# A change to a kernel

A Trainium2 kernel in raw Bass. Each change is traced through the code before it is run; then its result is given, and at the end why.

## The inputs

From the reference program:

~~~python
D_MODEL = 1024
BATCH = 1
SEQ = 1024
DEPTH = 2
DEC_BATCH = 8
DEC_SEQ = 1
PAST_LEN = 8192
PAGE_SIZE = 128
N_EVEN = (DEPTH + 1) // 2
N_ODD = DEPTH // 2
CHUNK = 64
EPS = 1e-6
NEG = -1e30
A_HEADS = 4
A_DK = 128
A_DV = 128
CONV_W = 4
A_QK = A_HEADS * A_DK
A_V = A_HEADS * A_DV
A_CONV_CH = 2 * A_QK + A_V
B_HEADS = 4
B_DK = 128
B_DV = 128
B_QK = B_HEADS * B_DK
B_V = B_HEADS * B_DV
ROPE_BASE = 10000.0
IN_A = A_CONV_CH + 2 * A_HEADS + A_V + 2 * B_QK + 2 * B_V
MIX_A = A_V + B_V
C_HEADS = 4
C_DK = 128
C_DV = 256
C_QK = C_HEADS * C_DK
C_V = C_HEADS * C_DV
IN_C = 2 * C_QK + 2 * C_V + 2 * C_HEADS
D_FF = 4 * D_MODEL
kernel_name = 'hybrid_gdn_retention_mlstm_step'
~~~

The reference program's inputs, by name, type and shape:

~~~text
x_prompt: float32 [1, 1024, 1024]
x_sample: float32 [8, 1, 1024]
state_conv_a: float32 [1, 8, 3, 1536]
state_delta_a: float32 [1, 8, 4, 128, 128]
state_ret_b: float32 [1, 8, 4, 128, 128]
state_mlstm_C: float32 [1, 8, 4, 128, 256]
state_mlstm_n: float32 [1, 8, 4, 128]
state_mlstm_m: float32 [1, 8, 4]
norm_mix_a: float32 [1, 1024]
w_in_a: float32 [1, 1024, 4104]
w_conv_a: float32 [1, 4, 1536]
a_log: float32 [1, 4]
dt_bias: float32 [1, 4]
gdn_gain: float32 [1, 128]
ret_gain: float32 [1, 128]
w_out_a: float32 [1, 1024, 1024]
norm_mix_c: float32 [1, 1024]
w_in_c: float32 [1, 1024, 3080]
b_gate_c: float32 [1, 8]
mlstm_gain: float32 [1, 256]
w_out_c: float32 [1, 1024, 1024]
norm_ffn: float32 [2, 1024]
w_up: float32 [2, 1024, 4096]
w_down: float32 [2, 4096, 1024]
final_gain: float32 [1024]
~~~

## The kernel

This version passes the check below. Parts that the changes do not touch are left out, as marked.

~~~python
from contextlib import ExitStack, contextmanager
import numpy as np
import concourse.bass as bass
from concourse import mybir
ALU = mybir.AluOpType
ACT = mybir.ActivationFunctionType
F32 = mybir.dt.float32
F32R = mybir.dt.float32r
P = 128
D_MODEL = 1024
SEQ = 1024
NB = 8
TOK = SEQ + NB
NT = 3
TT = TOK // NT
KC = D_MODEL // P
HEADS = 4
DK = 128
C = 128
NC_ = SEQ // C
LEVELS = 7
CONV_W = 4
D_FF = 4096
GROUPS = D_FF // D_MODEL
EPS = 1e-6
PAST_LEN = 8192
ROPE_BASE = 10000.0
QSCALE = DK ** -0.5
T_AB = 1
T_OUTA = T_AB + 2 * HEADS * 4
T_MLP0 = T_OUTA + KC + 1
T_GC = T_MLP0 + GROUPS * 2 * KC
T_C = T_GC + 1
T_OUTC = T_C + HEADS * 6
T_MLP1 = T_OUTC + KC + 1
TILES = T_MLP1 + GROUPS * 2 * KC
KTAIL = (1, 2)
PARTIAL = ((3, 0, 1, 2), (4, 5, 2, 3))
ORDER = ((4, 3, 0, 5, 1, 6, 2, 7), (0, 4, 5, 1, 2, 6, 3, 7))
IN_TURN = tuple(range(KC))
DELTA_FILL = {"start": 7, "conv q": 13, "conv k": 12, "conv v": 11, "norm": 3, "operands": 6, "invert": 2,
              "level": 0, "block": 0, "scan": 1, "state": 1, "residual": 1, "values": 1, "sample": 2, "rows": 3,
              "output": 4, "outer": 3}
RETENTION_FILL = {"gate": 5, "rope q": 10, "rope k": 10, "operands": 8, "scan": 8,
                  "state": 4, "sample": 4, "rows": 5, "outer": 6, "output": 8}
MLSTM_FILL = {"start": 7, "gate 0": 8, "gate 1": 8, "operands": 6, "scan": 8,
              "state": 5, "den": 6, "sample": 6, "rows": 9, "output": 14, "outer": 8}
SHORT_STEPS = ("sample", "rows")
MLSTM_LAST_FILL = {"start": 4, "gate 0": 4, "gate 1": 4, "operands": 4, "scan": 4,
                   "state": 3, "den": 3, "sample": 3, "rows": 7, "outer": 4, "output": 10}
V_GAIN = {"mix_a": 0, "ffn0": 8, "mix_c": 16, "ffn1": 24, "final": 32}
V_GDN, V_RET, V_ML = 40, 41, 42
V_DTB, V_ALOG, V_BI, V_BF = 44, 45, 46, 47
V_CONV = 48
V_M0 = V_CONV + 48
V_N0 = V_M0 + NB
V_HIST = V_N0 + HEADS * NB
V_ALL = V_HIST + 12 * 3 * NB
K_ID, K_ONE, K_CAUS = 0, P, 2 * P
K_RG = 3 * P
K_RK = K_RG + 8
K_ALL = K_RK + 4
class Tally:
    def __init__(self, eng, step):
        self.eng, self.step = eng, step
        self.n, self.names, self.last = {}, {}, None
        self.i, self.per = None, {}
    def _value(self, key):
        value = self.n[key]
        if self.i is not None and self.per.get(key):
            value = self.i * self.per[key] + value
        return value
    def made(self, sem):
        key = sem.name
        self.n[key] = self.n.get(key, 0) + 1
        self.last = (sem, key)
        self.at = self._value(key)
        return sem, 1
    def stepped(self):
        return self.made(self.step)
    def settle(self):
        self.eng.wait_ge(self.last[0], self.at)
    def awaited(self, sem, by=1):
        key = "w " + sem.name
        self.n[key] = self.n.get(key, 0) + by
        return sem, self._value(key)
    @contextmanager
    def loop(self, count, per):
        start = dict(self.n)
        with self.eng.Fori(0, count) as i:
            self.i, self.per = i, per
            yield i
            self.i, self.per = None, {}
        for key, value in self.n.items():
            turn = value - start.get(key, 0)
            assert turn == per.get(key, 0), (key, turn, per.get(key, 0))
            self.n[key] = start.get(key, 0) + count * turn
        if self.last:
            self.at = self.n[self.last[1]]
def build(nc, io):
    with ExitStack() as ctx:
        def sem(name):
            return ctx.enter_context(nc.semaphore(name))
        base = (nc.sbuf_base + 31) // 32 * 32
        cursor = [base]
        def place(name, shape, dtype=F32, at=None):
            size = int(np.prod(shape[1:])) * 4
            if at is None:
                at = cursor[0]
                cursor[0] += (size + 31) // 32 * 32
            return nc.alloc_sbuf_tensor_at(name, list(shape), dtype, offset=at)
        R = TOK * 4
        raw = [place(f"w_raw{s}", [P, KC, P]) for s in range(2)]
        w_hi = [place(f"w_hi{s}", [P, KC, P], F32R) for s in range(2)]
        w_lo = [place(f"w_lo{s}", [P, KC, P], F32R) for s in range(2)]
# ... lines 116 to 121 left out
        H = place("h", [P, KC, TOK])
        MIX = place("mix", [P, KC, TOK], at=h_at)
        extra = cursor[0]
        SSQ = place("ssq", [P, TOK])
        SQT = place("sq_third", [P, TOK])
        consts = place("consts", [P, K_ALL])
        vec = place("vec", [P, V_ALL])
# ... lines 129 to 132 left out
        S = place("state", [P, 2 * P + 1])
# ... lines 134 to 159 left out
        PJ = ctx.enter_context(nc.psum_tensor("proj", [P, NT, 512], F32))
        MB = [ctx.enter_context(nc.psum_tensor(f"bank{b}", [P, 512], F32)) for b in range(5)]
        w_loaded = [sem("w_loaded0"), sem("w_loaded1")]
        w_hi_done, w_split = sem("w_hi_done"), sem("w_split")
        proj_full, proj_drained = sem("proj_full"), sem("proj_drained")
        x_ready = sem("x_ready")
        mix_hi, h_added, rows_stored = sem("mix_hi"), sem("h_added"), sem("rows_stored")
        sq_made, ssq_added, rbc_ready = sem("sq_made"), sem("ssq_added"), sem("rbc_ready")
        consts_in, h_in = sem("consts_in"), [sem(f"h_in{i}") for i in range(KC)]
        h_spilled, mask_in, bconst_in = sem("h_spilled"), sem("mask_in"), sem("bconst_in")
        state_in, state_final, stored = sem("state_in"), sem("state_final"), sem("stored")
        dve_step, act_step = sem("dve_step"), sem("act_step")
        setup_done = sem("setup_done")
        to_act, to_dve, to_pe = sem("to_act"), sem("to_dve"), sem("to_pe")
        act_to_pe = sem("act_to_pe")
        y_done = sem("y_done")
        full = {r: [sem(f"full_{r}{b}") for b in range(5)] for r in ("dve", "act")}
        drained = {r: [sem(f"drained_{r}{b}") for b in range(5)] for r in ("dve", "act")}
        def third(a, tt):
            return a[:, tt * TT:(tt + 1) * TT]
        def chunk(a, c, n=1):
            return a[:, c * C:(c + n) * C]
        def rep(a, n):
            return a.unsqueeze(1).broadcast_to([a.shape[0], n, a.shape[1]])
        def spread(a, m):
            return a.unsqueeze(2).broadcast_to([a.shape[0], a.shape[1], m])
        def every_other(a, lv, which):
            return a.rearrange("p (n two b) -> p n two b", two=2, b=1 << lv)[:, :, which, :]
        def cut(a, n):
            return a.rearrange("p (n m) -> p n m", n=n)
        XR = {"mix0": 24, "xg1": 48, "hid0": 72, "xg2": 168, "mix1": 192, "xg3": 216, "hid1": 240}
        block = ctx.enter_context(nc.Block())
        @block.sync
        def _(sp):
            for t in range(2):
                sp.dma_start(raw[t][:], io["w_all"][t]).then_inc(w_loaded[t], 16)
            with sp.Fori(0, TILES // 2 - 1) as i:
                for s in range(2):
                    sp.wait_ge(w_split, 2 * i + s + 1)
                    sp.dma_start(raw[s][:], io["w_all"][2 * i + 2 + s]).then_inc(w_loaded[s], 16)
        @block.gpsimd
        def _(pool):
            def split(s, loads, done, free):
                pool.wait_ge(w_loaded[s], loads)
                if free is not None:
                    pool.wait_ge(proj_full, free)
                nc.gpsimd.tensor_tensor(w_hi[s][:], raw[s][:], rep(ones, KC), ALU.mult).then_inc(w_hi_done, 1)
                pool.wait_ge(w_hi_done, done)
                nc.gpsimd.tensor_tensor(w_lo[s][:], raw[s][:], w_hi[s][:].bitcast(F32),
                                        ALU.subtract).then_inc(w_split, 1)
            pool.wait_ge(consts_in, 32)
            for s in range(2):
                split(s, 16, s + 1, None)
            with pool.Fori(0, TILES // 2 - 1) as i:
                for s in range(2):
                    split(s, 16 * i + 32, 2 * i + s + 3, 6 * i + 3 * s + 3)
        @block.tensor
        def _(pe):
            n = Tally(pe, None)
            owner = [None] * 5
            def claim(b, reader):
                if owner[b]:
                    pe.wait_ge(drained[owner[b]][b], n.n["f" + owner[b] + str(b)])
                owner[b] = reader
            def publish(ins, b):
                key = "f" + owner[b] + str(b)
                n.n[key] = n.n.get(key, 0) + 1
                ins.then_inc(full[owner[b]][b], 1)
            def tile(t, slot, X, ready=None, first=False, order=IN_TURN, thirds=None):
                for _ in tile_steps(t, slot, X, ready, first, order, thirds):
                    pass
            def tile_steps(t, slot, X, ready=None, first=False, order=IN_TURN, thirds=None):
                hi, lo = X
                pe.wait_ge(w_split, t + 1)
                for tt in range(NT):
                    if thirds:
                        pe.wait_ge(x_ready, thirds[tt])
                    if not first:
                        pe.wait_ge(proj_drained, 3 * t + tt - 2)
                    for at, k in enumerate(order):
                        if ready is not None:
                            pe.wait_ge(x_ready, ready + 3 * at + tt + 1)
                        for j, (w, x) in enumerate(((w_hi, hi), (w_hi, lo), (w_lo, hi))):
                            last = nc.tensor.matmul(PJ[:, tt, 0:TT], w[slot][:, k, :],
                                                    x[:, k, tt * TT:(tt + 1) * TT],
                                                    start=(at == 0 and j == 0),
                                                    stop=(at == len(order) - 1 and j == 2))
                        if at == len(order) - 1:
                            last.then_inc(proj_full, 1)
                        yield
            def norm_finish(number):
                pe.wait_ge(ssq_added, 21 * (number + 1))
                for tt in range(NT):
                    claim(tt, "act")
                    publish(nc.tensor.matmul(MB[tt][:, 0:TT], ones, third(SSQ, tt), start=True, stop=True), tt)
            def over_partitions(lhs, src, reader):
                for tt in range(NT):
                    claim(tt, reader)
                    publish(nc.tensor.matmul(MB[tt][:, 0:TT], lhs, third(src, tt), start=True, stop=True), tt)
            def per_chunk(b, reader, half, f):
                claim(b, reader)
                for q in range(4):
                    last = f(MB[b][:, q * C:(q + 1) * C], 4 * half + q)
                publish(last, b)
            def turned(b, reader, src, half):
                per_chunk(b, reader, half, lambda o, c: nc.tensor.transpose(o, chunk(src, c), ident))
            def mm(o, l, r, start=True, stop=True):
                return nc.tensor.matmul(o, l, r, start=start, stop=stop)
            def sel(row, rows):
                return consts[0:rows, K_ID + row:K_ID + row + 1].broadcast_to([rows, P])
            def sample_outer(values):
                pe.wait_ge(*n.awaited(to_pe))
                claim(4, "dve")
                nc.tensor.transpose(MB[4][0:NB, 0:P], small[:, 0:NB], ident)
                for j, v in enumerate(values):
                    last = nc.tensor.transpose(MB[4][0:NB, (j + 1) * P:(j + 2) * P], v, ident)
                publish(last, 4)
            def mixer_ab(s, h, delta):
# ... lines 278 to 362 left out
            def mixer_c(s, h):
# ... lines 364 to 425 left out
                for j in range(2):
                    yield "outer"
                    pe.wait_ge(*n.awaited(to_pe))
                    for half in range(2):
                        b = (3, 0)[half]
                        claim(b, "dve")
                        publish(mm(MB[b][:], krow[0:NB, :], s[13][0:NB, half * 512:(half + 1) * 512]), b)
            def out_partial(layer, t0, X, ready):
                pe.wait_ge(proj_drained, 3 * t0 + 3)
                pe.sem_inc(proj_full, 3)
                for j in range(4):
                    t = t0 + 1 + j
                    yield from tile_steps(t, t % 2, X, ready if j == 0 else None,
                                          order=IN_TURN[:KC - KTAIL[layer]])
            def out_rest(layer, t0, X, ready):
                hi, lo = X
                thi, tlo = tail_w[layer]
                t, kt = t0 + 5, KTAIL[layer]
                split = [ready + 3 * (KC - kt) + kt * (tt + 1) for tt in range(NT)]
                for chunk_ in ORDER[layer]:
# ... lines 446 to 450 left out
                    for tt in range(NT):
# ... lines 452 to 457 left out
                        publish(last, tt)
            def mlp(t0, X, Y, ready, hid, order):
                with n.loop(GROUPS - 1, {}) as g:
                    for k in range(KC):
                        tile(t0 + 16 * g + k, (t0 + k) % 2, X, ready if k == 0 else None, order=order)
                    for k in range(KC):
                        tile(t0 + 16 * g + 8 + k, (t0 + k) % 2, Y, hid + 24 * g if k == 0 else None)
                g = GROUPS - 1
                for k in range(KC):
                    tile(t0 + 16 * g + k, (t0 + k) % 2, X)
                for k in range(KC):
                    tile(t0 + 16 * g + 8 + k, (t0 + k) % 2, Y, hid + 24 * g if k == 0 else None)
            def rows_turned(rows, count):
                pe.wait_ge(*n.awaited(to_pe))
                for half in range(2):
                    claim(half, "dve")
                    for q in range(4):
                        last = nc.tensor.transpose(MB[half][:, q * count:(q + 1) * count],
                                                   rows[0:count, (4 * half + q) * C:(4 * half + q + 1) * C],
                                                   consts[0:count, K_ID:K_ID + count])
                    publish(last, half)
            def projections(t0, count, X):
                for t in range(t0, t0 + count):
                    yield from tile_steps(t, t % 2, X)
            def weave(mixer, following, fill):
                for place in mixer:
                    for _ in range(fill[place]):
                        next(following, None)
                for _ in following:
                    pass
            XA, XB = ops
            pe.wait_ge(setup_done, 1)
            pe.wait_ge(consts_in, 32)
            tile(0, 0, XA, 0, first=True)
            norm_finish(0)
            for _ in projections(T_AB, 4, XA):
                pass
            rows_turned(rows_a, 36)
            for u in range(2 * HEADS):
                mixer = mixer_ab(slots[0], u % HEADS, u < HEADS)
                following = (projections(T_AB + 4 * u + 4, 4, XA) if u < 2 * HEADS - 1
                             else out_partial(0, T_OUTA, XA, XR["mix0"]))
                weave(mixer, following, DELTA_FILL if u < HEADS else RETENTION_FILL)
            out_rest(0, T_OUTA, XA, XR["mix0"])
            norm_finish(1)
            mlp(T_MLP0, XB, XA, XR["xg1"], XR["hid0"], ORDER[0])
            tile(T_GC, T_GC % 2, XB, XR["xg2"])
            norm_finish(2)
            for _ in projections(T_C, 6, XB):
                pass
            rows_turned(rows_c, 100)
            for u in range(HEADS):
                following = (projections(T_C + 6 * u + 6, 6, XB) if u < HEADS - 1
                             else out_partial(1, T_OUTC, XB, XR["mix1"]))
                weave(mixer_c(slots[1], u), following, MLSTM_FILL if u < HEADS - 1 else MLSTM_LAST_FILL)
            out_rest(1, T_OUTC, XB, XR["mix1"])
            norm_finish(3)
            mlp(T_MLP1, XA, XB, XR["xg3"], XR["hid1"], ORDER[1])
            norm_finish(4)
        @block.vector
        def _(v):
            n = Tally(v, dve_step)
            tt_, ts_, stt = nc.vector.tensor_tensor, nc.vector.tensor_scalar, nc.vector.scalar_tensor_tensor
            def take(b):
                v.wait_ge(*n.awaited(full["dve"][b]))
                return MB[b]
            def done(b):
                return n.made(drained["dve"][b])
            def step(ins):
                ins.then_inc(*n.stepped())
                n.settle()
            def tell(sem):
                n.settle()
                v.sem_inc(*n.made(sem))
            def drain(t, tt, f):
                v.wait_ge(proj_full, 3 * t + tt + 1)
                f(PJ[:, tt, 0:TT], tt).then_inc(proj_drained, 1)
            def vcol(k):
                return vec[:, k:k + 1]
            def norm_chunk(c, at, tt, number, gain, X, hi_by_act=False):
                hh = H[:, c, tt * TT:(tt + 1) * TT]
                if hi_by_act:
                    v.wait_ge(*n.awaited(sq_made))
                if X is not None:
                    hi, lo = (x[:, c, tt * TT:(tt + 1) * TT] for x in X)
                    if not hi_by_act:
                        step(ts_(hi, hh, vcol(gain + c), None, ALU.mult))
                    stt(lo, hh, vcol(gain + c), hi.bitcast(F32), ALU.mult, ALU.subtract).then_inc(x_ready, 1)
                if not hi_by_act:
                    v.wait_ge(*n.awaited(sq_made))
                if at:
                    tt_(third(SSQ, tt), third(SSQ, tt), third(SQT, tt), ALU.add).then_inc(ssq_added, 1)
                    v.wait_ge(ssq_added, 21 * number + 3 * (at - 1) + tt + 1)
            def project(t, dst, scale=None):
                for _ in project_steps(t, dst, scale):
                    pass
            def project_steps(t, dst, scale=None):
                def f(ps, tt):
                    if scale is None:
                        return tt_(third(dst, tt), ps, third(rbc, tt), ALU.mult)
                    return stt(third(dst, tt), ps, scale, third(rbc, tt), ALU.mult, ALU.mult)
                for tt in range(NT):
                    drain(t, tt, f)
                    yield
            def projections(s, t0, u, count):
                order = (3, 0, 1, 2) if count == 4 else (4, 5, 2, 3, 0, 1)
                for j in range(count):
                    yield from project_steps(t0 + count * u + j, s[order[j]], QSCALE if (count, order[j]) == (6, 1) else None)
            def weave(mixer, following, fill, per=KC):
                steps = thirds = 0
                for place in mixer:
                    steps += fill[place]
                    if place not in SHORT_STEPS:
                        for _ in range(steps // per - thirds):
                            next(following, None)
                        thirds = steps // per
                for _ in following:
                    pass
            def all_drained(t):
                v.wait_ge(proj_drained, 3 * t + 3)
            def residual(t, c, at, number, gain, X):
                for tt in range(NT):
                    hh = H[:, c, tt * TT:(tt + 1) * TT]
                    drain(t, tt, lambda ps, tt: tt_(hh, hh, ps, ALU.add))
                    v.wait_ge(proj_drained, 3 * t + tt + 1)
                    norm_chunk(c, at, tt, number, gain, X)
            def out_start(layer, t0, X):
                for c in range(KC - KTAIL[layer]):
                    v.wait_ge(*n.awaited(mix_hi))
                    for tt in range(NT):
                        hi, lo = (x[:, c, tt * TT:(tt + 1) * TT] for x in X)
                        tt_(lo, MIX[:, c, tt * TT:(tt + 1) * TT], hi.bitcast(F32), ALU.subtract).then_inc(x_ready, 1)
                    if c == 0:
                        v.wait_ge(w_split, t0 + 1)
                        m = 4 * KTAIL[layer]
                        for dst, src in zip(tail_w[layer], (w_hi, w_lo)):
# ... lines 594 to 596 left out
            def out_partial(s, layer, t0):
                for j in range(4):
                    dst = s[PARTIAL[layer][j]]
                    for tt in range(NT):
                        drain(t0 + 1 + j, tt, lambda ps, tt: nc.vector.tensor_copy(third(dst, tt), ps))
                        yield
            def out_rest(s, layer, t0, number, gain, X, loads):
                t = t0 + 5
                before = None
                for at, c in enumerate(ORDER[layer]):
                    v.wait_ge(h_in[c], 16 * loads)
                    for tt in range(NT):
                        hh = H[:, c, tt * TT:(tt + 1) * TT]
                        if c not in PARTIAL[layer]:
                            drain(t, tt, lambda ps, tt: tt_(hh, hh, ps, ALU.add))
                        else:
                            ps, part = take(tt), third(s[c], tt)
                            tt_(part, part, ps[:, 0:TT], ALU.add).then_inc(*done(tt))
                            n.settle()
                            tt_(hh, hh, part, ALU.add).then_inc(*n.made(h_added))
                        if before:
                            norm_chunk(*before, number, gain, X, hi_by_act=True)
# ... lines 619 to 621 left out
            def mix_split(X, layer, tt):
                if tt >= 0:
                    for c in range(KC - KTAIL[layer], KC):
                        hi, lo = (x[:, c, tt * TT:(tt + 1) * TT] for x in X)
                        m = MIX[:, c, tt * TT:(tt + 1) * TT]
                        v.wait_ge(*n.awaited(mix_hi))
                        tt_(lo, m, hi.bitcast(F32), ALU.subtract).then_inc(x_ready, 1)
            def sample_outer(vm, j):
                step(tt_(cut(vm[0:NB, 0:NB * P], NB), rep(vrow[0:NB, j * P:(j + 1) * P], NB),
                         spread(consts[0:NB, K_ID:K_ID + NB], P), ALU.mult))
            def mixer_ab(s, h, delta, unit):
                def gate():
                    v.wait_ge(*n.awaited(to_dve))
                    step(stt(MIX[:, unit, :], s[16][:], 1.0, s[3][:], ALU.add, ALU.mult))
                def conv(x):
# ... lines 637 to 640 left out
                    for i in range(3):
                        sh = 3 - i
                        hist = vec[:, V_HIST + (3 * blk + i) * NB:V_HIST + (3 * blk + i + 1) * NB]
                        stt(dst[:, SEQ:TOK], hist, vcol(w + i), dst[:, SEQ:TOK], ALU.mult, ALU.add).then_inc(*n.stepped())
                        step(stt(dst[:, sh:SEQ], src[:, 0:SEQ - sh], vcol(w + i), dst[:, sh:SEQ], ALU.mult, ALU.add))
                    nc.vector.tensor_copy(convo[:, blk, 0:3], src[:, SEQ - 3:SEQ])
# ... lines 647 to 649 left out
                def silu(x):
                    v.wait_ge(*n.awaited(to_dve))
                    return stt(s[4 + x][:], (s[10], s[12], s[13])[x][:], 1.0, s[4 + x][:], ALU.add, ALU.mult)
                if delta:
# ... lines 654 to 656 left out
                    for tt in range(NT):
                        ps = take(tt)
                        nc.vector.tensor_copy(third(s[7], tt), ps[:, 0:TT]).then_inc(*done(tt))
                    n.settle()
                    for c in range(NC_):
# ... lines 662 to 701 left out
                for half in range(2):
# ... lines 703 to 707 left out
                    else:
                        ts_(chunk(s[16], 4 * half, 4), ps[:], consts[:, K_RK + h:K_RK + h + 1], None, ALU.mult).then_inc(*done(half))
                for half in range(2):
                    ps = take(2 + half)
# ... lines 712 to 724 left out
                if delta:
                    Pm, Dm, E = s[11], s[14], s[15]
                    def even_blocks(a, lv):
                        return cut(a, 4).rearrange("p q (n two b) -> p q n two b", two=2, b=1 << lv)[:, :, :, 0, :]
                    def cut_free(a, n):
                        return a[:, :, 0].rearrange("p (q m) -> p q m", q=n)
# ... lines 731 to 750 left out
                    for lv in range(1, LEVELS):
# ... lines 752 to 758 left out
                        for half in range(2):
                            if lv < LEVELS - 1:
                                b = (2, 4)[half]
                                ps = take(b)
                                d = every_other(chunk(Dm, 4 * half, 4), lv, 0)
                                tt_(d, d, every_other(ps[:], lv, 0), ALU.subtract).then_inc(*done(b))
                            b = (3, half)[half]
                            ps = take(b)
                            e = every_other(chunk(E, 4 * half, 4), lv, 1)
                            tt_(e, e, every_other(ps[:], lv, 1), ALU.subtract).then_inc(*done(b))
                            n.settle()
                            if lv < LEVELS - 1:
# ... lines 771 to 779 left out
                for c in range(NC_):
                    if delta:
                        ps = take(0)
                        stt(resid[:], ps[:, 0:P], negbe[:, c, h:h + 1], chunk(s[17], c), ALU.mult, ALU.add).then_inc(*done(0))
                        tell(to_pe)
                        yield "residual"
# ... lines 786 to 790 left out
                    gl = s[7][:, c * C + C - 1:c * C + C] if delta else consts[:, K_RG + 4 + h:K_RG + 5 + h]
                    stt(S[:, 0:P], S[:, 0:P], gl, ps[:, 0:P], ALU.mult, ALU.add).then_inc(*done(3))
                    n.settle()
                    if c < NC_ - 1:
# ... lines 795 to 805 left out
                KS = small[:, 4 * NB:6 * NB].rearrange("p (b two) -> p b two", two=2)[:, :, 0]
                QS = small[:, 4 * NB:6 * NB].rearrange("p (b two) -> p b two", two=2)[:, :, 1]
# ... lines 808 to 816 left out
                step(tt_(sm[3], sm[6], vs, ALU.mult))
                tt_(OT[:, SEQ:TOK] if not delta else sm[7], sm[2], sm[3], ALU.add).then_inc(*n.made(to_pe))
                yield "rows"
                ps = take(4)
# ... lines 821 to 829 left out
                SS = cut(s[9][:, 0:NB * P], NB)
# ... lines 831 to 843 left out
                if unit == 2 * HEADS - 1:
                    for tt in range(NT):
                        v.wait_ge(*n.awaited(to_dve))
                        o, m = third(OT, tt), MIX[:, unit, tt * TT:(tt + 1) * TT]
                        step(tt_(o, o, third(s[12], tt), ALU.mult))
                        stt(m, o, gain, m, ALU.mult, ALU.mult).then_inc(*n.made(to_act))
                        mix_split(ops[0], 0, tt - 1)
                    return
# ... lines 852 to 854 left out
            def mixer_c(s, h, start=None):
                q, k = s[0], s[1]
                for tt in range(NT):
                    ps = take(tt)
                    nc.vector.tensor_copy(third(s[12], tt), ps[:, 0:TT]).then_inc(*done(tt))
                n.settle()
                for c in range(NC_):
# ... lines 862 to 902 left out
                for c in range(NC_):
                    ps = take(3)
                    stt(S[:], S[:], s[6][:, c * C + C - 1:c * C + C], ps[:, 0:2 * P + 1], ALU.mult, ALU.add).then_inc(*done(3))
                    n.settle()
                    if c < NC_ - 1:
# ... lines 908 to 981 left out
                for j in range(2):
                    x = s[(12, 14)[j]]
                    step(stt(x[:], x[:], vcol(V_ML + j), s[10][:], ALU.mult, ALU.mult))
                    step(tt_(MIX[:, 2 * h + j, :], MIX[:, 2 * h + j, :], x[:], ALU.mult))
            def mlp(t0, X, Y, number, gain, Xn):
                def up(t, c):
                    for tt in range(NT):
                        drain(t, tt, lambda ps, tt: tt_(T_third[:], ps, third(rbc, tt), ALU.mult))
                        v.wait_ge(proj_drained, 3 * t + tt + 1)
                        step(stt(U_third[:], T_third[:], 0.0, T_third[:], ALU.max, ALU.mult))
                        hi, lo = (y[:, c, tt * TT:(tt + 1) * TT] for y in Y)
                        step(nc.vector.tensor_copy(hi, U_third[:]))
                        tt_(lo, U_third[:], hi.bitcast(F32), ALU.subtract).then_inc(x_ready, 1)
                v.wait_ge(*n.awaited(rbc_ready))
                with n.loop(GROUPS - 1, {dve_step.name: 2 * NT * KC}) as g:
                    for c in range(KC):
                        up(t0 + 16 * g + c, c)
                    for c in range(KC):
                        for tt in range(NT):
                            hh = H[:, c, tt * TT:(tt + 1) * TT]
                            drain(t0 + 16 * g + 8 + c, tt, lambda ps, tt: tt_(hh, hh, ps, ALU.add))
                t1 = t0 + 16 * (GROUPS - 1)
                for c in range(KC):
                    up(t1 + c, c)
                v.wait_ge(x_ready, XR["hid0" if number == 2 else "hid1"] + 24 * GROUPS)
                for c in range(KC):
                    residual(t1 + 8 + c, c, c, number, gain, Xn)
            XA, XB = ops
            nc.vector.memset(eps[:, 0:1], EPS)
            nc.vector.memset(eps[:, 1:2], 1.0)
            v.wait_ge(consts_in, 32)
            for a, m in ((V_CONV, 48), (V_GDN, 4)):
                last = ts_(vec[:, a:a + m], vec[:, a:a + m], 0.5, None, ALU.mult)
            last.then_inc(setup_done, 1)
            for c in range(KC):
                v.wait_ge(h_in[c], 16)
                for tt in range(NT):
                    norm_chunk(c, c, tt, 0, V_GAIN["mix_a"], XA, hi_by_act=True)
            s = slots[0]
            step(nc.vector.memset(rows_a[0:36, :], 0.0))
            v.wait_ge(*n.awaited(rbc_ready))
            for tt in range(NT):
                v.wait_ge(proj_full, tt + 1)
                step(tt_(s[12][0:HEADS, tt * TT:(tt + 1) * TT], PJ[0:HEADS, tt, 0:TT], rbc[0:HEADS, tt * TT:(tt + 1) * TT], ALU.mult))
                tt_(rows_a[32:36, tt * TT:(tt + 1) * TT], PJ[32:36, tt, 0:TT],
                    rbc[32:36, tt * TT:(tt + 1) * TT], ALU.mult).then_inc(proj_drained, 1)
            v.wait_ge(proj_drained, NT)
            first = projections(s, T_AB, 0, 4)
            a = s[12][0:HEADS, :]
            ts_(a, a, vec[0:HEADS, V_DTB:V_DTB + 1], None, ALU.add).then_inc(*n.made(to_act))
            n.settle()
            next(first)
            v.wait_ge(*n.awaited(to_dve))
            step(ts_(negea[0:HEADS, :], negea[0:HEADS, :], -1.0, None, ALU.mult))
            step(stt(a, a, 0.0, s[13][0:HEADS, :], ALU.max, ALU.add))
            step(ts_(a, a, negea[0:HEADS, :], None, ALU.mult))
            next(first)
            v.wait_ge(mask_in, 16)
            step(nc.vector.tensor_tensor_scan(rows_a[0:HEADS, :], s[11][0:HEADS, :], a, 0.0, ALU.mult, ALU.add))
            ts_(rows_a[32:36, :], rows_a[32:36, :], 0.5, 0.5, ALU.mult, ALU.add).then_inc(*n.made(to_pe))
            for _ in first:
                pass
            for half in range(2):
                ps = take(half)
# ... lines 1046 to 1048 left out
            v.wait_ge(*n.awaited(to_dve))
            step(stt(negbe[:], negbe[:], -1.0, gcol[:, :, 32:36], ALU.mult, ALU.mult))
            v.wait_ge(mask_in, 32)
            for u in range(2 * HEADS):
# ... lines 1053 to 1069 left out
            for tt in range(NT):
                v.wait_ge(proj_full, 3 * T_GC + tt + 1)
                step(tt_(I[:, tt * TT:(tt + 1) * TT], PJ[0:HEADS, tt, 0:TT], rbc[0:HEADS, tt * TT:(tt + 1) * TT], ALU.mult))
                tt_(F[:, tt * TT:(tt + 1) * TT], PJ[32:36, tt, 0:TT], rbc[32:36, tt * TT:(tt + 1) * TT],
                    ALU.mult).then_inc(proj_drained, 1)
            all_drained(T_GC)
            first = projections(s, T_C, 0, 6)
            step(ts_(I, I, vec[0:HEADS, V_BI:V_BI + 1], None, ALU.add))
            ts_(F, F, vec[0:HEADS, V_BF:V_BF + 1], None, ALU.add).then_inc(*n.made(to_act))
            n.settle()
            next(first)
# ... lines 1081 to 1096 left out
            ts_(rows_c[64:68, :], Mr, -1.0, None, ALU.mult)
            tt_(rows_c[96:100, :], I, B, ALU.subtract).then_inc(*n.made(to_pe))
            n.settle()
            tell(to_act)
# ... lines 1101 to 1122 left out
            for c in range(KC):
                stt(H[:, c, :], H[:, c, :], vcol(V_GAIN["final"] + c), rbc[:], ALU.mult, ALU.mult).then_inc(y_done, 1)
        @block.scalar
        def _(a):
            n = Tally(a, act_step)
            act = nc.scalar.activation
            LNEXP = "natural_log_exp_and_others"
            def take(b):
                a.wait_ge(*n.awaited(full["act"][b]))
                return MB[b]
            def done(b):
                return n.made(drained["act"][b])
            def step(ins):
                ins.then_inc(*n.stepped())
                n.settle()
            def tell(sem):
                n.settle()
                a.sem_inc(*n.made(sem))
            def rsqrt_of_banks(dst, scale, sig, by_third=False):
                for tt in range(NT):
                    ps = take(tt)
                    act(third(dst, tt), ps[:, 0:TT], ACT.Ln, bias=eps[:, 0:1], scale=scale).then_inc(*done(tt))
                n.settle()
                for part in [third(dst, tt) for tt in range(NT)] if by_third else [dst[:]]:
                    act(part, part, ACT.Exp, scale=-0.5).then_inc(*n.made(sig))
            def squares(c, at, tt, number):
                hh = H[:, c, tt * TT:(tt + 1) * TT]
                if at >= 2:
                    a.wait_ge(ssq_added, 21 * number + 3 * (at - 2) + tt + 1)
                act(third(SQT if at else SSQ, tt), hh, ACT.Square).then_inc(sq_made, 1)
            def norm_of(t0, number, after=None, layer=None, high=None):
                t = t0
                for at, c in enumerate(IN_TURN if layer is None else ORDER[layer]):
                    partial = layer is not None and c in PARTIAL[layer]
                    for tt in range(NT):
                        if partial:
                            a.wait_ge(*n.awaited(h_added))
                        else:
                            a.wait_ge(proj_drained, 3 * t + tt + 1)
                        if high:
                            X, gain = high
# ... lines 1164 to 1170 left out
            def store(dst, src):
                a.dma_start(dst, src).then_inc(stored, 16)
            def mix_high(layer, X):
                for c in range(KC - KTAIL[layer]):
                    act(X[0][:, c, :], MIX[:, c, :], ACT.Copy).then_inc(mix_hi, 1)
            def mix_high_last(layer, X):
                for tt in range(NT):
                    a.wait_ge(*n.awaited(to_act))
                    for c in range(KC - KTAIL[layer], KC):
                        act(X[0][:, c, tt * TT:(tt + 1) * TT], MIX[:, c, tt * TT:(tt + 1) * TT],
                            ACT.Copy).then_inc(mix_hi, 1)
            def reload(src, base, chunks):
                for c in chunks:
                    a.wait_ge(x_ready, base + (3 * c + 3 if len(chunks) > 2 else 3 * KC))
                    a.dma_start(H[:, c, :], src[c]).then_inc(h_in[c], 16)
            def mixer_ab(s, h, delta, start=None, midway=None):
                a.wait_ge(*n.awaited(to_act))
# ... lines 1188 to 1192 left out
                if delta:
                    for tt in range(NT):
                        ps = take(tt)
                        act(third(s[8], tt), ps[:, 0:TT], ACT.Copy).then_inc(*done(tt))
                act(s[16][:], s[3][:], ACT.Tanh, scale=0.5).then_inc(*n.made(to_dve))
                if delta:
                    a.wait_ge(*n.awaited(to_act))
# ... lines 1200 to 1214 left out
                    OT = s[6]
                else:
                    for x in range(2):
                        rot = s[(12, 14)[x]]
                        act(rot[0:64, :], s[x][64:128, :], ACT.Copy)
                        act(rot[64:128, :], s[x][0:64, :], ACT.Copy).then_inc(*n.made(to_dve))
                    OT = s[11]
                for c in range(NC_):
                    ps = take(2)
                    act(chunk(OT, c), ps[:, 0:C], ACT.Copy).then_inc(*done(2))
                n.settle()
                if midway:
# ... lines 1227 to 1234 left out
            def mixer_c(s, h, start=None, midway=None):
# ... lines 1236 to 1241 left out
                for j in range(2):
                    last = act(s[16 + j][:], s[4 + j][:], ACT.Tanh, scale=0.5)
                last.then_inc(*n.made(to_dve))
                a.wait_ge(*n.awaited(to_act))
                act(s[11][:, 0:SEQ], s[11][:, 0:SEQ], ACT.Exp)
                for j in (8, 10):
                    act(small[:, j * NB:(j + 1) * NB], small[:, j * NB:(j + 1) * NB], ACT.Exp)
                for tt in range(NT):
                    ps = take(tt)
                    act(third(s[6], tt), ps[:, 0:TT], ACT.Exp).then_inc(*done(tt))
                n.settle()
                tell(to_dve)
                for c in range(NC_):
                    for j, x in enumerate((12, 14)):
                        ps = take(j)
                        act(chunk(s[x], c), ps[:, 0:C], ACT.Copy).then_inc(*done(j))
                tell(to_dve)
                if midway:
                    midway()
                a.wait_ge(*n.awaited(to_act))
                act(s[10][:], s[12][:], ACT.Square)
                act(s[11][:], s[14][:], ACT.Square).then_inc(*n.made(act_to_pe))
                nc.scalar.preload_act_table_set(LNEXP)
                rsqrt_of_banks(s[10], 1.0 / (2 * P), to_dve, by_third=midway is not None)
                a.wait_ge(*n.awaited(to_act))
                store(io["s_state_c"][h].rearrange("p (b v) -> p b v", b=NB), ss_c[:])
                store(io["p_state_c"][h], S[:, 0:2 * P])
                store(io["p_n"][h], S[:, 2 * P:2 * P + 1])
                store(io["s_n"][h], vec[:, V_N0 + h * NB:V_N0 + (h + 1) * NB])
            a.dma_start(consts[:], io["consts"]).then_inc(consts_in, 16)
            a.dma_start(vec[:], io["vec"]).then_inc(consts_in, 16)
            for c in range(KC):
                a.dma_start(H[:, c, :], io["x"][c]).then_inc(h_in[c], 16)
            a.dma_start(slots[0][11][0:HEADS, :], io["scan_mask"]).then_inc(mask_in, 16)
            a.wait_ge(setup_done, 1)
            XH = ops[0][0]
            for c in range(KC):
                a.wait_ge(h_in[c], 16)
                for tt in range(NT):
                    act(XH[:, c, tt * TT:(tt + 1) * TT], H[:, c, tt * TT:(tt + 1) * TT], ACT.Copy,
                        scale=vec[:, V_GAIN["mix_a"] + c:V_GAIN["mix_a"] + c + 1])
                    squares(c, c, tt, 0)
            nc.scalar.preload_act_table_set(LNEXP)
            rsqrt_of_banks(rbc, 1.0 / D_MODEL, rbc_ready)
            a.wait_ge(x_ready, 24)
            a.wait_ge(mask_in, 16)
            a.dma_start(levels[:], io["levels"].rearrange("p (l m) -> p l m", l=LEVELS + 1)).then_inc(mask_in, 16)
            s = slots[0]
            a.wait_ge(*n.awaited(to_act))
            t = s[13][0:HEADS, :]
            step(act(t, s[12][0:HEADS, :], ACT.Abs))
            step(act(t, t, ACT.Exp, scale=-1.0))
            act(negea[0:HEADS, :], vec[0:HEADS, V_ALOG:V_ALOG + 1], ACT.Exp)
            step(act(t, t, ACT.Ln, bias=eps[0:HEADS, 1:2]))
            act(rows_a[32:36, :], rows_a[32:36, :], ACT.Tanh, scale=0.5).then_inc(*n.made(to_dve))
            a.wait_ge(*n.awaited(to_act))
            act(negbe[:], gcol[:, :, 0:HEADS], ACT.Exp).then_inc(*n.made(to_dve))
            for u in range(2 * HEADS):
                if u == HEADS:
                    a.wait_ge(proj_drained, 3 * (T_AB + 4 * u))
                    a.dma_start(s[4][:], io["cos"]).then_inc(bconst_in, 16)
                    a.dma_start(s[5][:], io["sin"]).then_inc(bconst_in, 16)
                    a.dma_start(s[8][:, 0:8 * P], io["retention"]).then_inc(bconst_in, 16)
                if u < 2 * HEADS - 1:
                    mixer_ab(s, u % HEADS, u < HEADS)
                else:
                    mixer_ab(s, u % HEADS, False, lambda: mix_high(0, ops[0]),
                             lambda: reload(io["x"], XR["mix0"], [c for c in ORDER[0] if c < KC - KTAIL[0]]))
            a.dma_start(io["conv_rows"], convo[:].rearrange("p a b -> p (a b)")).then_inc(rows_stored, 16)
# ... lines 1311 to 1313 left out
            def spill(c):
                a.dma_start(io["h_spill"][c], H[:, c, :]).then_inc(h_spilled, 16)
# ... lines 1316 to 1378 left out
def kernel(x_prompt, x_sample, state_conv_a, state_delta_a, state_ret_b, state_mlstm_C, state_mlstm_n, state_mlstm_m,
# ... lines 1380 to 1383 left out
    def arr(a):
        return np.asarray(a)
    f = np.float32
    def tiles_of(w, rows, cols):
        w = arr(w)[rows:rows + D_MODEL]
        return [w[:, c:c + P].reshape(KC, P, P).transpose(1, 0, 2) for c in cols]
    def gate_tile(w, first, second):
        t = np.zeros((D_MODEL, P), f)
        t[:, 0:HEADS] = arr(w)[:, first:first + HEADS]
        t[:, 32:32 + HEADS] = arr(w)[:, second:second + HEADS]
        return t.reshape(KC, P, P).transpose(1, 0, 2)
    def mlp_tiles(layer):
        out = []
        for g in range(GROUPS):
            out += tiles_of(w_up[layer], 0, range(g * D_MODEL, (g + 1) * D_MODEL, P))
            out += tiles_of(w_down[layer], g * D_MODEL, range(0, D_MODEL, P))
        return out
    def out_tiles(w, layer):
        tail = np.zeros((P, KC, P), f)
        for k in range(KTAIL[layer]):
            for j, c in enumerate(PARTIAL[layer]):
                r = (KC - KTAIL[layer] + k) * P
                tail[:, 4 * k + j] = w[r:r + P, c * P:(c + 1) * P]
        full = [c for c in ORDER[layer] if c not in PARTIAL[layer]]
        return [tail] + tiles_of(w, 0, [c * P for c in (*PARTIAL[layer], *full)])
# ... lines 1409 to 1421 left out
    w_all = np.stack(tiles).reshape(TILES, P, KC * P)
    vec = np.zeros((P, V_ALL), f)
# ... lines 1424 to 1438 left out
    def by_head(st):
        return arr(st)[0].transpose(1, 2, 0, 3).reshape(HEADS, P, -1)
# ... lines 1441 to 1449 left out
    io = {k: nc.dram_tensor(k, a.shape, F32, kind="ExternalInput").ap() for k, a in ins.items()}
    io.update({k: nc.dram_tensor(k, s, F32, kind="ExternalOutput").ap() for k, s in outs.items()})
    io["h_spill"] = nc.dram_tensor("h_spill", (KC, P, TOK), F32, kind="Internal").ap()
# ... lines 1453 to 1458 left out
    def samples(a, v):
        return np.ascontiguousarray(a.reshape(HEADS, P, NB, v).transpose(2, 0, 1, 3))[None]
# ... lines 1461 to 1466 left out
~~~

## The check

Each version is built for the chip and then run in the instruction-level simulator with its race detector on. The run must end, and the outputs must be finite and agree with the reference within bounds. A version can fail by a data race, a semaphore race, a deadlock, NaN or inf, wrong values, a read of memory that it has not written, or a refusal by the build. The simulator fills memory that was never written with NaN and refuses most reads of bytes that still belong to an earlier tile. The race detector takes semaphore waits and drains, with what follows from them, as order. Queue order serves between TensorE's matmuls and transposes, except in the row-tile case below; on another engine it does not order a compute instruction's write after an earlier compute instruction's read, whatever the distance. It also counts as data races, when nothing orders them, two engines on one PSUM bank and 32-partition quadrant, reads included; two matmuls from different row tiles of one tiling mode into one bank and quadrant; and two Pool instructions in which different Q7 cores both read or both write the same 16 partitions, the cores being counted from each operand's start partition. A wait on an engine's compute instruction covers its earlier compute instructions. Most reads of SBUF or PSUM bytes last written under another tensor's name are refused, padding included.

## Change 1, to the kernel above

~~~diff
--- before.py
+++ after.py
@@ -37,6 +37,7 @@
 KTAIL = (1, 2)
 PARTIAL = ((3, 0, 1, 2), (4, 5, 2, 3))
 ORDER = ((4, 3, 0, 5, 1, 6, 2, 7), (0, 4, 5, 1, 2, 6, 3, 7))
+HI_BY_ACT = 2
 IN_TURN = tuple(range(KC))
 DELTA_FILL = {"start": 7, "conv q": 13, "conv k": 12, "conv v": 11, "norm": 3, "operands": 6, "invert": 2,
               "level": 0, "block": 0, "scan": 1, "state": 1, "residual": 1, "values": 1, "sample": 2, "rows": 3,
@@ -191,8 +192,11 @@
         block = ctx.enter_context(nc.Block())
         @block.sync
         def _(sp):
-            for t in range(2):
-                sp.dma_start(raw[t][:], io["w_all"][t]).then_inc(w_loaded[t], 16)
+            sp.dma_start(raw[0][:], io["w_all"][0]).then_inc(w_loaded[0], 16)
+            for c in range(KC):
+                sp.dma_start(H[:, c, :], io["x"][c]).then_inc(h_in[c], 16)
+                if c == 2:
+                    sp.dma_start(raw[1][:], io["w_all"][1]).then_inc(w_loaded[1], 16)
             with sp.Fori(0, TILES // 2 - 1) as i:
                 for s in range(2):
                     sp.wait_ge(w_split, 2 * i + s + 1)
@@ -210,6 +214,12 @@
             pool.wait_ge(consts_in, 32)
             for s in range(2):
                 split(s, 16, s + 1, None)
+            for c in range(1, KC):
+                for tt in range(NT):
+                    pool.wait_ge(sq_made, 3 * c + tt + 1)
+                    if c > 1:
+                        pool.wait_ge(ssq_added, 3 * (c - 2) + tt + 1)
+                    nc.gpsimd.tensor_tensor(third(SSQ, tt), third(SSQ, tt), third(SQT, tt), ALU.add).then_inc(ssq_added, 1)
             with pool.Fori(0, TILES // 2 - 1) as i:
                 for s in range(2):
                     split(s, 16 * i + 32, 2 * i + s + 3, 6 * i + 3 * s + 3)
@@ -225,17 +235,16 @@
                 key = "f" + owner[b] + str(b)
                 n.n[key] = n.n.get(key, 0) + 1
                 ins.then_inc(full[owner[b]][b], 1)
-            def tile(t, slot, X, ready=None, first=False, order=IN_TURN, thirds=None):
-                for _ in tile_steps(t, slot, X, ready, first, order, thirds):
+            def tile(t, slot, X, ready=None, order=IN_TURN, thirds=None):
+                for _ in tile_steps(t, slot, X, ready, order, thirds):
                     pass
-            def tile_steps(t, slot, X, ready=None, first=False, order=IN_TURN, thirds=None):
+            def tile_steps(t, slot, X, ready=None, order=IN_TURN, thirds=None):
                 hi, lo = X
                 pe.wait_ge(w_split, t + 1)
                 for tt in range(NT):
                     if thirds:
                         pe.wait_ge(x_ready, thirds[tt])
-                    if not first:
-                        pe.wait_ge(proj_drained, 3 * t + tt - 2)
+                    pe.wait_ge(proj_drained, 3 * t + tt - 2)
                     for at, k in enumerate(order):
                         if ready is not None:
                             pe.wait_ge(x_ready, ready + 3 * at + tt + 1)
@@ -247,6 +256,17 @@
                         if at == len(order) - 1:
                             last.then_inc(proj_full, 1)
                         yield
+            def first_tile(X):
+                hi, lo = X
+                pe.wait_ge(w_split, 1)
+                for k in range(KC):
+                    for tt in range(NT):
+                        pe.wait_ge(x_ready, 3 * k + tt + 1)
+                        for j, (w, x) in enumerate(((w_hi, hi), (w_hi, lo), (w_lo, hi))):
+                            last = nc.tensor.matmul(PJ[:, tt, 0:TT], w[0][:, k, :], x[:, k, tt * TT:(tt + 1) * TT],
+                                                    start=(k == 0 and j == 0), stop=(k == KC - 1 and j == 2))
+                        if k == KC - 1:
+                            last.then_inc(proj_full, 1)
             def norm_finish(number):
                 pe.wait_ge(ssq_added, 21 * (number + 1))
                 for tt in range(NT):
@@ -488,7 +508,7 @@
             XA, XB = ops
             pe.wait_ge(setup_done, 1)
             pe.wait_ge(consts_in, 32)
-            tile(0, 0, XA, 0, first=True)
+            first_tile(XA)
             norm_finish(0)
             for _ in projections(T_AB, 4, XA):
                 pass
@@ -1016,8 +1036,17 @@
             for c in range(KC):
                 v.wait_ge(h_in[c], 16)
                 for tt in range(NT):
-                    norm_chunk(c, c, tt, 0, V_GAIN["mix_a"], XA, hi_by_act=True)
+                    hi, lo = (x[:, c, tt * TT:(tt + 1) * TT] for x in XA)
+                    hh, gain = H[:, c, tt * TT:(tt + 1) * TT], vcol(V_GAIN["mix_a"] + c)
+                    made = n.awaited(sq_made)
+                    if tt < HI_BY_ACT:
+                        v.wait_ge(*made)
+                    else:
+                        step(ts_(hi, hh, gain, None, ALU.mult))
+                    stt(lo, hh, gain, hi.bitcast(F32), ALU.mult, ALU.subtract).then_inc(x_ready, 1)
             s = slots[0]
+            v.wait_ge(x_ready, 24)
+            v.wait_ge(sq_made, 24)
             step(nc.vector.memset(rows_a[0:36, :], 0.0))
             v.wait_ge(*n.awaited(rbc_ready))
             for tt in range(NT):
@@ -1268,18 +1297,18 @@
                 store(io["p_state_c"][h], S[:, 0:2 * P])
                 store(io["p_n"][h], S[:, 2 * P:2 * P + 1])
                 store(io["s_n"][h], vec[:, V_N0 + h * NB:V_N0 + (h + 1) * NB])
+            nc.scalar.preload_act_table_set(LNEXP)
             a.dma_start(consts[:], io["consts"]).then_inc(consts_in, 16)
             a.dma_start(vec[:], io["vec"]).then_inc(consts_in, 16)
-            for c in range(KC):
-                a.dma_start(H[:, c, :], io["x"][c]).then_inc(h_in[c], 16)
             a.dma_start(slots[0][11][0:HEADS, :], io["scan_mask"]).then_inc(mask_in, 16)
             a.wait_ge(setup_done, 1)
             XH = ops[0][0]
             for c in range(KC):
                 a.wait_ge(h_in[c], 16)
                 for tt in range(NT):
-                    act(XH[:, c, tt * TT:(tt + 1) * TT], H[:, c, tt * TT:(tt + 1) * TT], ACT.Copy,
-                        scale=vec[:, V_GAIN["mix_a"] + c:V_GAIN["mix_a"] + c + 1])
+                    if tt < HI_BY_ACT:
+                        act(XH[:, c, tt * TT:(tt + 1) * TT], H[:, c, tt * TT:(tt + 1) * TT], ACT.Copy,
+                            scale=vec[:, V_GAIN["mix_a"] + c:V_GAIN["mix_a"] + c + 1])
                     squares(c, c, tt, 0)
             nc.scalar.preload_act_table_set(LNEXP)
             rsqrt_of_banks(rbc, 1.0 / D_MODEL, rbc_ready)
~~~

### Trace

1. Hunks in order.
- `HI_BY_ACT = 2` is a new constant.
- Sync: raw[0], then the H chunks (`h_in[c]`), with raw[1] after chunk 2; ACT loses the H loads.
- Pool: 21 adds of SQT into SSQ between the first two splits and the loop; it waits on `sq_made` and `ssq_added` and increments `ssq_added`.
- PE: `tile` and `tile_steps` lose `first`; `first_tile` runs k outermost over the three PJ banks; the start call changes to it.
- DVE: the first norm no longer sums squares; it makes hi for third 2 itself, makes every lo, then waits for `x_ready` 24 and `sq_made` 24 before the rows_a memset.
- ACT: an early table preload; hi copies only for thirds 0 and 1.

2. Sync queue. Does moving raw[1] behind three H loads leave anyone stuck? None of the initial DMAs waits. Pool's first split needs `w_loaded[0]` 16 and the second `w_loaded[1]` 16. The loop's first reload of raw[0] waits `w_split` 1, its first reload of raw[1] waits `w_split` 2. Each w_loaded semaphore has one load in flight, since the next load waits for the split that consumed the last one. The start has no cycle.

3. `h_in[c]` now takes its first 16 from SP and later ones from ACT. Can a wait for 16 be met by a mixture? The later `reload` waits on `x_ready` of at least 24 plus more. The `x_ready` increments of the first norm follow DVE's `v.wait_ge(h_in[c], 16)`, and ACT itself waited for the same value. The second load is ordered after the first landed and after both waits. Closed.

4. ACT first norm, c=0: for tt=0 and 1 a Copy into XH then a Square into SSQ; for tt=2 only the Square. `sq_made` reaches 3. At c=1 the squares go to SQT and `sq_made` reaches 6. At c=2, tt=0, `a.wait_ge(ssq_added, 21 * number + 3 * (at - 2) + tt + 1)` needs 1. At c=7, tt=2 it needs 18 and raises `sq_made` to 24.

5. Pool against those numbers. c=1, tt=0 waits `sq_made` 4: the SQT third is complete, and the earlier SSQ square (increment 1) is covered as an earlier instruction of ACT. Its increment makes `ssq_added` 1, which releases ACT's c=2, tt=0 square. c=2, tt=0 waits `sq_made` 7 and `ssq_added` 1, its own previous write of that third. c=4, tt=1 waits 14 and 8; the c=3, tt=1 add is number 3*2+2 = 8. c=7, tt=2 waits 24 and 18 and produces 21. Each SQT overwrite follows its read, and each SSQ read-modify-write follows the last.

6. Is that Pool instruction legal? The Trainium skill's PSUM page bars GpSimd from PSUM; `SSQ` and `SQT` are SBUF tensors from `place`. The operands are F32 [128, 344] and all start at partition 0, so each Q7 core keeps its own partitions. The GPSIMD page warns that consecutive Pool instructions are not a barrier; here the same core serves the same partitions, and the explicit `ssq_added` wait orders them besides.

7. Does Pool's stay in the adds block PE? Tile 0 needs `w_split` 1, issued before the adds. PE reaches tile 1 after `norm_finish(0)`, which waits `ssq_added` 21; tile 1 needs `w_split` 2, also already issued. Tile 2 needs the Pool loop, which starts once the adds are issued and then needs `proj_full` 3 from tile 0. ACT and DVE need nothing from tile 2 to finish the first norm. No cycle.

8. DVE hi and lo. tt=0,1: `made` is `sq_made` 3c+tt+1. The Copy of that third precedes the Square that increments, so hi is present. tt=2: the wait is skipped though the count advances. hi is written by `step(ts_(...))`, which settles on dve_step before `stt` reads it. H arrived by `h_in[c]` 16, and the gain by `consts_in` 32. Every third of hi has exactly one writer: ACT below `HI_BY_ACT`, DVE at 2. `x_ready` still totals 24, so `XR["mix0"]` = 24 holds.

9. Later counts: the "w sq_made" tally is 24 as before, so the next norm waits 25. ssq_added is 21, and norm 1 adds to it from DVE. Does a Pool increment race with those? PE waits for 21 before filling the act banks, ACT drains them and raises `rbc_ready`, and DVE waits for that. Ordered.

10. `first_tile`. k=0, tt=0 waits `x_ready` 1; k=3, tt=1 waits 11; k=7, tt=2 waits 24. PJ is [P, 3, 512] F32, so each third has its own 2 KiB bank, and three open groups do not clear one another's bits: the PSUM page gives the cleared region as one bank. `start` occurs once per bank at k=0, j=0, and `stop` at k=7, j=2. `proj_full` gets 1, 2, 3 in order. `w[0][:, k, :]` picks slot 0 of both lists, ready by `w_split` 1. DVE reads bank tt after `proj_full` tt+1.

11. Removed argument: the printed callers of `tile` pass `ready` fourth and `order` by name, and the inner positional call matches the new signature. Tile 0 never reaches the `3 * t + tt - 2` wait.

12. Removed DVE waits on `ssq_added`: what did they guard after the norm? The next instruction is the rows_a memset. Reads of H by DVE end with `x_ready` 24, those by ACT with `sq_made` 24, and both are awaited. SSQ and SQT are now read by Pool, which these two waits do not cover. Could rows_a share those bytes? SSQ is excluded: in the passing code PE's norm read of SSQ was already unordered with this memset. The placement of rows_a is left out, so overlap with SQT is neither shown nor excluded; nothing printed puts it there. All following slot writes on DVE come after `rbc_ready`, thus after all 21 adds.

13. ACT preload: the skill's table pages put copy-like fillers in every set and warn that a missing function gives garbage, but also say a compiler pass puts a load before each activation that needs one. The second preload still precedes Ln. ACT reads `vec` after `setup_done`, itself after `consts_in` 32.

14. Weighing: semaphore totals agree, SSQ and SQT alternate properly among ACT, Pool and PE, and the three banks are separate. The riskiest new access is Pool's SSQ/SQT add against ACT's next square, closed by ACT's wait `3 * (at - 2) + tt + 1` and Pool's `sq_made` wait. The residual doubt is the unseen placement of rows_a. The forecast is that the version passes.

Verdict before the run: it passes the check (chance of passing: 85 in 100).

### Result

The version passed the check.

## Why change 1 passed

A near version failed with a data race:

~~~text
RaceCondition: Single-core race (core 0)
WRITE(gate_rows_a_123) without proper synchronization with prior op READ(h_59) which is Activation instruction #43, but this WRITE is only synchronized with Activation instructions through #42.
Prior Instruction I-19987 : ACT Activation wait:S[ssq_added]>=18 out=[dt.float32@sq_third_62_set+688:[[1032, 128], [1, 344]]] in=[dt.float32@h_59_set+7912:[[8256, 128], [1, 344]], 0, 1, 0] func=ActivationFunctionType.Square  update:S[sq_made]++1
Current Instruction I-14412 : DVE Memset out=[dt.float32@gate_rows_a_123_set:[[1032, 36], [1, 1032]]] mode=Const constant=0  update:S[dve_step]++1
~~~

From that version to this one:

~~~diff
--- before.py
+++ after.py
@@ -1046,4 +1046,6 @@
                     stt(lo, hh, gain, hi.bitcast(F32), ALU.mult, ALU.subtract).then_inc(x_ready, 1)
             s = slots[0]
+            v.wait_ge(x_ready, 24)
+            v.wait_ge(sq_made, 24)
             step(nc.vector.memset(rows_a[0:36, :], 0.0))
             v.wait_ge(*n.awaited(rbc_ready))
@@ -1296,4 +1298,5 @@
                 store(io["p_n"][h], S[:, 2 * P:2 * P + 1])
                 store(io["s_n"][h], vec[:, V_N0 + h * NB:V_N0 + (h + 1) * NB])
+            nc.scalar.preload_act_table_set(LNEXP)
             a.dma_start(consts[:], io["consts"]).then_inc(consts_in, 16)
             a.dma_start(vec[:], io["vec"]).then_inc(consts_in, 16)
~~~

The easiest place to break was the `rows_a[0:36, :]` memset. The message shows that `rows_a` shares bytes with `h`; its placement is not printed. The prior access is the Square I-19987, reading `h_59_set+7912`, and 7 × 1032 + 2 × 344 = 7912, so it is chunk 7, third 2. Its `wait:S[ssq_added]>=18` fits c=7, tt=2.

For that third `tt < HI_BY_ACT` is false, so DVE makes hi itself and never waits for `sq_made` 24. Its last wait there is 23, from tt=1, which fits "only synchronized with Activation instructions through #42". `v.wait_ge(sq_made, 24)` covers #43. `v.wait_ge(x_ready, 24)` covers DVE's own last `stt` reads of H, which queue order does not protect against a later write; the near run does not name that pair, so a race there is likely, not run separately.

Before the change, `norm_chunk(..., hi_by_act=True)` waited on `sq_made` in every third and on `ssq_added` after each add, through 21. Moving the adds to Pool removed the latter and the DVE-made third removed the former.

The deciding rule comes from the check and the message: a compute instruction's write over aliased bytes must be ordered after every earlier reader, by waits or drains and what follows from them. The preload line, the other difference, orders nothing between these two accesses.

On a chip. No chip run of this version is shown, and a pass in the simulator leaves that open.

The trace in hindsight. The forecast was right. Step 12 decided it: reads of H end with `x_ready` 24 on DVE and `sq_made` 24 on ACT, and both are awaited before the memset. It reached this without knowing that `rows_a` lies over H, which the near run's message shows. Step 12 rested on the left-out placement of `rows_a` and kept an overlap with SQT open; since Pool's last reads of SQT are not covered by the two waits, the clean run under the race detector settles that doubt for the simulator. Step 14 ranked the Pool adds as the riskiest access, whereas the near run broke at the memset.

To carry over. When an engine's per-third wait is skipped because it now makes that operand itself, or its adds move to another engine, check the next write into memory that may alias the input: it needs waits or drains, with what follows from them, covering the last read by each engine, its own included.
